# A change to a kernel

A Trainium2 kernel in Tile. Each change is traced through the code before it is run; then its result is given, and at the end why.

## The inputs

From the reference program:

~~~python
D_MODEL = 2048
BATCH = 1
SEQ = 256
DEPTH = 1
CHUNK = 64
GLA_HEADS = 4
GLA_DK = 128
GLA_DV = 256
GLA_QK = GLA_HEADS * GLA_DK
GLA_V = GLA_HEADS * GLA_DV
GLA_LORA = 16
GLA_TAU = 16.0
RWKV_HEADS = 16
RWKV_HD = 64
RWKV_W = RWKV_HEADS * RWKV_HD
DECAY_LORA = 96
AAA_LORA = 96
GATE_LORA = 256
GN_EPS = 64e-5
N_BRANCH = 2
D_FF = 5632
NORM_EPS = 1e-6
GLA_SPLITS = (GLA_QK, GLA_QK, GLA_V, GLA_V, GLA_LORA)
GLA_IN = 2 * GLA_QK + 2 * GLA_V + GLA_LORA
RWKV_SPLITS = (RWKV_W, RWKV_W, RWKV_W, DECAY_LORA, AAA_LORA, GATE_LORA)
RWKV_IN = 3 * RWKV_W + DECAY_LORA + AAA_LORA + GATE_LORA
D_IN = GLA_IN + RWKV_IN + N_BRANCH * D_MODEL
BRANCH_IN = GLA_V + RWKV_W
kernel_name = "hybrid_gla_rwkv7_macaron_block"
_first_inputs = setup_inputs
_narrow_inputs = setup_inputs
~~~

The reference program's inputs, by name, type and shape:

~~~text
x: float32 [1, 256, 2048]
ffn1_norm: float32 [1, 2048]
ffn1_wg: float32 [1, 2048, 5632]
ffn1_wu: float32 [1, 2048, 5632]
ffn1_wd: float32 [1, 5632, 2048]
mix_norm: float32 [1, 2048]
w_in: float32 [1, 2048, 10704]
gla_w_a2: float32 [1, 16, 512]
gla_b_a: float32 [1, 512]
gla_gn_w: float32 [1, 256]
rwkv_mu: float32 [1, 3520]
rwkv_w0: float32 [1, 1024]
rwkv_w_w2: float32 [1, 96, 1024]
rwkv_a0: float32 [1, 1024]
rwkv_w_a2: float32 [1, 96, 1024]
rwkv_w_g2: float32 [1, 256, 1024]
rwkv_k_k: float32 [1, 1024]
rwkv_k_a: float32 [1, 1024]
rwkv_r_k: float32 [1, 16, 64]
rwkv_lnx_w: float32 [1, 1024]
rwkv_lnx_b: float32 [1, 1024]
gate_b: float32 [1, 4096]
w_branch: float32 [1, 2048, 2048]
w_out: float32 [1, 2048, 2048]
ffn2_norm: float32 [1, 2048]
ffn2_wg: float32 [1, 2048, 5632]
ffn2_wu: float32 [1, 2048, 5632]
ffn2_wd: float32 [1, 5632, 2048]
final_norm: float32 [2048]
~~~

## The kernel

This version passes the check below.

~~~python
import math
from contextlib import ExitStack, contextmanager
import numpy as np
import concourse.bacc as bacc
import concourse.bass as bass
import concourse.tile as tile
from concourse import mybir
from concourse._compat import with_exitstack
from concourse.bass_utils import run_bass_kernel_spmd
F32 = mybir.dt.float32
F32R = mybir.dt.float32r
U8 = mybir.dt.uint8
AF = mybir.ActivationFunctionType
ALU = mybir.AluOpType
AX = mybir.AxisListType
P = 128
SEQ = 256
D = 2048
D_FF = 5632
CH = 64
NB = 512
NT = SEQ // P
EPS = 1e-6
GN_EPS = 64e-5
DECAY = math.exp(-0.5)
Q_OFF, K_OFF, V_OFF, R_OFF, A_OFF = 0, 512, 1024, 2048, 3072
RR_OFF, RK_OFF, RV_OFF, LORA_OFF, GATE_OFF = 3088, 4112, 5136, 6160, 6608
C_ID, C_ME, C_MO, C_MI, C_EYE, C_BLK, C_SCAN, C_SEL = 0, 128, 192, 256, 320, 384, 512, 1024
C_MSK = 1026
C_N = C_MSK + 12 * 64
LEVELS = (1, 2, 4, 8, 16, 32)
R_F1, R_MIX, R_F2, R_W0, R_A0, R_KK, R_KA, R_RK = 0, 16, 32, 48, 56, 64, 72, 80
R_MUR, R_MUK, R_BA, R_MUW, R_MUA, R_MUG = 88, 96, 104, 108, 109, 110
R_N = 112
def constants():
    c = np.zeros((P, C_N), np.float32)
    i = np.arange(P)
    s = i % CH
    t = np.arange(CH)
    c[:, C_ID:C_ID + P] = np.eye(P)
    strict = (s[:, None] < t[None, :]).astype(np.float32)
    low = (i < CH)[:, None]
    c[:, C_ME:C_ME + CH] = np.where(low, -strict, strict)
    c[:, C_MO:C_MO + CH] = np.where(low, strict, -strict)
    c[:, C_MI:C_MI + CH] = s[:, None] <= t[None, :]
    c[:, C_EYE:C_EYE + CH] = s[:, None] == t[None, :]
    c[:, C_BLK:C_BLK + P] = (i[:, None] // CH) == (i[None, :] // CH)
    c[:, C_SCAN:C_SCAN + 512] = (np.arange(512) % CH != 0)[None, :]
    c[:, C_SEL:C_SEL + 2] = (i[:, None] // CH) == np.arange(2)[None, :]
    for n, w in enumerate(LEVELS):
        same = (s[:, None] // (2 * w)) == (t[None, :] // (2 * w))
        row = same & ((s[:, None] // w) % 2 == 1) & ((t[None, :] // w) % 2 == 0)
        col = same & ((s[:, None] // w) % 2 == 0) & ((t[None, :] // w) % 2 == 1)
        c[:, C_MSK + 2 * n * CH:C_MSK + (2 * n + 1) * CH] = row
        c[:, C_MSK + (2 * n + 1) * CH:C_MSK + (2 * n + 2) * CH] = col
    return c
@with_exitstack
def block_kernel(ctx, tc, A, out, dbg=None):
    nc = tc.nc
    PSUM, DRAM = bass.MemoryType.PSUM, bass.MemoryType.DRAM
    const = ctx.enter_context(tc.tile_pool(name="const", bufs=1))
    actp = ctx.enter_context(tc.tile_pool(name="actp", bufs=1))
    small = ctx.enter_context(tc.tile_pool(name="small", bufs=4))
    tiny = ctx.enter_context(tc.tile_pool(name="tiny", bufs=4))
    dram = ctx.enter_context(tc.tile_pool(name="dram", bufs=1, space=DRAM))
    pmm = ctx.enter_context(tc.tile_pool(name="pmm", bufs=4, space=PSUM))
    psm = ctx.enter_context(tc.tile_pool(name="psm", bufs=4, space=PSUM))
    cnt = [0]
    def nm(s):
        cnt[0] += 1
        return f"{s}_{cnt[0]}"
    def mk(pool, shape, tag, dtype=F32, bufs=None):
        return pool.tile(shape, dtype, tag=tag, name=nm(tag), bufs=bufs)
    def h2(shape):
        return mk(small, shape, "h2")
    def tn(shape, tag, bufs=2):
        return mk(tiny, shape, tag, bufs=bufs)
    def pst(shape):
        return mk(psm, shape, "ps")
    def tap(name, ap):
        if dbg and name in dbg:
            nc.sync.dma_start(dbg[name], ap)
    @contextmanager
    def phase(name):
        with tc.tile_pool(name=name, bufs=1, reuse_waits="tile") as pool:
            yield pool
    def mm(*args, **kw):
        tc.keep_in_program_order(nc.tensor.matmul(*args, **kw))
    def tr(*args):
        tc.keep_in_program_order(nc.tensor.transpose(*args))
    now, side = [0.0], []
    def later(gen, delay=0.0):
        side.append([now[0] + delay, len(side), gen])
    def step(task):
        wait = next(task[2], None)
        if wait is None:
            side.remove(task)
        else:
            task[0] = max(task[0], now[0] - 3.0) + wait
    def tick(us):
        now[0] += us
        for task in sorted(side, key=lambda a: a[0]):
            if task[0] <= now[0]:
                step(task)
    def drain(until=None):
        while side and not (until and until()):
            step(min(side, key=lambda a: a[0]))
    cst = const.tile([P, C_MSK], F32, name="cst")
    msk = const.tile([P, 2 * len(LEVELS), CH], U8, name="msk")
    vec = const.tile([P, R_N], F32, name="vec")
    nc.sync.dma_start(cst[:, 0:P], A["c_f32"][:, 0:P])
    ident = cst[:, C_ID:C_ID + P]
    eye = cst[:, C_EYE:C_EYE + CH]
    blk = cst[:, C_BLK:C_BLK + P]
    scanm = cst[:, C_SCAN:C_SCAN + 512]
    mu = A["rwkv_mu"][0]
    def vectors():
        rows = h2([P, P])
        nc.gpsimd.memset(rows, 0.0)
        for r0, src in (
            (R_F1, A["ffn1_norm"][0]),
            (R_MIX, A["mix_norm"][0]),
            (R_F2, A["ffn2_norm"][0]),
            (R_W0, A["rwkv_w0"][0]),
            (R_A0, A["rwkv_a0"][0]),
            (R_KK, A["rwkv_k_k"][0]),
            (R_KA, A["rwkv_k_a"][0]),
            (R_RK, A["rwkv_r_k"][0].rearrange("h d -> (h d)")),
            (R_MUR, mu[0:1024]),
            (R_MUK, mu[1024:2048]),
            (R_BA, A["gla_b_a"][0]),
            (R_MUG, mu[3264:3520]),
        ):
            v = src.rearrange("(r c) -> r c", c=P)
            nc.gpsimd.dma_start(rows[r0:r0 + v.shape[0], :], v)
        nc.gpsimd.dma_start(rows[R_MUW:R_MUW + 2, 0:96], mu[3072:3264].rearrange("(r c) -> r c", c=96))
        pv = pst([P, P])
        tr(pv[:, 0:R_N], rows[0:R_N, :], ident[0:R_N, 0:R_N])
        nc.vector.tensor_copy(vec, pv[:, 0:R_N])
    def col(r, n=P):
        return vec[0:n, r:r + 1]
    wpool = {}
    def wload(parts, width):
        raw = mk(wpool["pool"], [P, 4, NB], "raw", bufs=wpool["raw"])
        for src, off, n in parts:
            nc.sync.dma_start(raw[:, :, off:off + n], src.rearrange("(k p) n -> p k n", p=P))
        res = []
        for h in range(2):
            hi = mk(wpool["pool"], [P, 2, NB], "hi", F32R, wpool["split"])
            lo = mk(wpool["pool"], [P, 2, NB], "lo", F32R, wpool["split"])
            src = raw[:, 2 * h:2 * h + 2, 0:width]
            with tc.high_priority():
                nc.scalar.copy(hi[:, :, 0:width], src)
                nc.vector.tensor_sub(lo[:, :, 0:width], src, hi.bitcast(F32)[:, :, 0:width])
            for k in range(2):
                res.append((hi[:, k, 0:width], lo[:, k, 0:width]))
        return res
    def linear(xhl, nk, wsrc, width=NB):
        ps = [mk(pmm, [P, NB], "pm") for _ in range(NT)]
        for kg in range(nk // 4):
            for j, (hi, lo) in enumerate(wload(wsrc(kg * 4 * P), width)):
                kt = 4 * kg + j
                for t in range(NT):
                    xh, xl = xhl(kt, t)
                    o = ps[t][:, 0:width]
                    mm(o, xh, hi, start=kt == 0, stop=False)
                    mm(o, xh, lo, start=False, stop=False)
                    mm(o, xl, hi, start=False, stop=kt == nk - 1)
                tick(6 * width / 2400)
        return ps
    def cols(w, c0, n=NB):
        return lambda r0: [(w[r0:r0 + 4 * P, c0:c0 + n], 0, n)]
    def rsqrt(dst, ss, scale, eps):
        v = tn(list(ss.shape), "rsv")
        h = tn(list(ss.shape), "rsh")
        nc.vector.tensor_scalar(v, ss, scale, eps, ALU.mult, ALU.add)
        nc.gpsimd.memset(h, -0.5)
        nc.gpsimd.tensor_tensor(dst, v, h, ALU.pow)
    def split(hi, lo, src):
        nc.scalar.copy(hi, src)
        nc.vector.tensor_sub(lo, src, hi.bitcast(F32))
    class Normed:
        def __init__(self, x, g0):
            self.x, self.g0, self.done = x, g0, 0
            self.part = tn([P, NT, 4], "part")
            self.rinv = tn([P, NT], "rinv")
            if g0 is not None:
                self.xh = mk(actp, [P, D // P, SEQ], "xh", F32R)
                self.xl = mk(actp, [P, D // P, SEQ], "xl", F32R)
        def stats(self, c):
            for t in range(NT):
                sq = h2([P, NB])
                nc.scalar.activation(sq, self.x[:, t, c * NB:(c + 1) * NB], AF.Square,
                                     accum_out=self.part[:, t, c:c + 1])
            if c == 3:
                ss = tn([P, NT], "ss")
                nc.vector.tensor_reduce(ss, self.part, AX.X, ALU.add)
                rsqrt(self.rinv, ss, 1.0 / D, EPS)
        def block(self, c):
            x, xh, xl = self.x, self.xh, self.xl
            for kt in range(4 * c, 4 * c + 4, 2):
                yield 1.0
                ps = pst([P, 2, SEQ])
                for j in range(2):
                    for t in range(NT):
                        tr(ps[:, j, t * P:(t + 1) * P], x[:, t, (kt + j) * P:(kt + j + 1) * P], ident)
                for j in range(2):
                    g = col(self.g0 + kt + j)
                    nc.scalar.activation(xh[:, kt + j, :], ps[:, j, :], AF.Copy, scale=g)
                    nc.vector.scalar_tensor_tensor(
                        xl[:, kt + j, :], ps[:, j, :], g, xh.bitcast(F32)[:, kt + j, :], ALU.mult, ALU.subtract)
            self.stats(c)
            self.done += 1
        def __call__(self, kt, t):
            drain(lambda: self.done > kt // 4)
            return self.xh[:, kt, t * P:(t + 1) * P], self.xl[:, kt, t * P:(t + 1) * P]
    def transposed(srcs, hi, lo):
        for t in range(NT):
            yield 2.0
            ps = pst([P, 4, P])
            for j in range(4):
                tr(ps[:, j, :], srcs[t][:, j * P:(j + 1) * P], ident)
            split(hi[:, :, t * P:(t + 1) * P], lo[:, :, t * P:(t + 1) * P], ps)
    def of(tiles):
        def get(kt, t):
            drain(lambda: len(tiles) > kt // 4)
            hi, lo = tiles[kt // 4]
            return hi[:, kt % 4, t * P:(t + 1) * P], lo[:, kt % 4, t * P:(t + 1) * P]
        return get
    def ffn(pool, x, xT, wg, wu, wd, then):
        for b0, nb in ((0, 4), (4, 4), (8, 3)):
            hid = []
            def hidden(hs):
                hi, lo = mk(pool, [P, 4, SEQ], "hid", F32R, 12), mk(pool, [P, 4, SEQ], "hid", F32R, 12)
                yield from transposed(hs, hi, lo)
                hid.append((hi, lo))
            for b in range(b0, b0 + nb):
                pg = linear(xT, 16, cols(wg, b * NB))
                pu = linear(xT, 16, cols(wu, b * NB))
                hs = []
                for t in range(NT):
                    s = h2([P, NB])
                    nc.scalar.activation(s, pg[t], AF.Silu, scale=xT.rinv[:, t:t + 1])
                    nc.vector.scalar_tensor_tensor(s, pu[t], xT.rinv[:, t:t + 1], s, ALU.mult, ALU.mult)
                    hs.append(s)
                later(hidden(hs))
            xhl = of(hid)
            for c in range(D // NB):
                pd = linear(xhl, 4 * nb, cols(wd[b0 * NB:(b0 + nb) * NB], c * NB))
                for t in range(NT):
                    xs = x[:, t, c * NB:(c + 1) * NB]
                    nc.vector.scalar_tensor_tensor(xs, pd[t], 0.5, xs, ALU.mult, ALU.add)
                if b0 == 8:
                    then(c)
    xd = dram.tile([P, NT, D], F32, name="xd")
    with phase("f1") as f1:
        wpool.update(pool=f1, raw=4, split=5)
        x = mk(f1, [P, NT, D], "x")
        for h in range(4):
            for t in range(NT):
                hs = slice(h * NB, (h + 1) * NB)
                nc.sync.dma_start(x[:, t, hs], A["x"][0, t * P:(t + 1) * P, hs])
        vectors()
        n1 = Normed(x, R_F1)
        for c in range(4):
            later(n1.block(c))
        n2 = []
        def to_mixer(c):
            if not n2:
                n2.append(Normed(x, R_MIX))
            later(n2[0].block(c), 1.5)
        ffn(f1, x, n1, A["ffn1_wg"][0], A["ffn1_wu"][0], A["ffn1_wd"][0], to_mixer)
        nc.gpsimd.dma_start(cst[:, P:C_MSK], A["c_f32"][:, P:C_MSK])
        mf = mk(f1, [P, 2 * len(LEVELS), CH], "hid", F32, 12)
        nc.gpsimd.dma_start(mf.rearrange("p a b -> p (a b)"), A["c_f32"][:, C_MSK:C_N])
        nc.vector.tensor_copy(msk, mf)
        tap("x1", x)
        nc.gpsimd.dma_start(xd, x)
        xT = n2[0]
        rinv = xT.rinv
        w_in = A["w_in"][0]
        def lora_cols(r0):
            return [(w_in[r0:r0 + 4 * P, A_OFF:A_OFF + 16], 0, 16),
                    (w_in[r0:r0 + 4 * P, LORA_OFF:LORA_OFF + 448], 16, 448)]
        lora_ps = linear(xT, 16, lora_cols, 464)
    mixer = ExitStack()
    mw = mixer.enter_context(phase("mw"))
    wpool.update(pool=mw, raw=3, split=3)
    mg = mixer.enter_context(phase("mg"))
    def ot():
        return mk(mg, [P, 4, SEQ], "ot", F32R, 6)
    def rowscaled(ps, width=NB):
        res = []
        for t in range(NT):
            s = h2([P, NB])
            nc.scalar.activation(s[:, 0:width], ps[t][:, 0:width], AF.Copy, scale=rinv[:, t:t + 1])
            res.append(s)
        return res
    def chan_major(dsts, srcs, scale=1.0):
        for t in range(NT):
            yield 2.0
            ps = pst([P, 4, P])
            for j in range(4):
                tr(ps[:, j, :], srcs[t][:, j * P:(j + 1) * P], ident)
            j = 0
            for d in dsts:
                n = d.shape[1]
                nc.scalar.mul(d[:, :, t * P:(t + 1) * P], ps[:, j:j + n, :], scale)
                j += n
    def shifted(d, p, m, n=P):
        nc.vector.tensor_sub(d[0:n, 1:SEQ], p[0:n, 0:SEQ - 1], p[0:n, 1:SEQ])
        nc.vector.tensor_scalar(d[0:n, 0:1], p[0:n, 0:1], -1.0, None, ALU.mult)
        nc.vector.scalar_tensor_tensor(p[0:n], d[0:n], m, p[0:n], ALU.mult, ALU.add)
    lora = const.tile([P, 4, SEQ], F32, name="lora")
    gla_a = tn([16, SEQ], "gla_a", 1)
    w_lo, a_lo, g_lo = lora[0:96, 0, :], lora[0:96, 1, :], lora[:, 2:4, :]
    def low_rank(tok):
        for t in range(NT):
            yield 2.0
            ps = pst([P, 4, P])
            psa = pst([P, P])
            tr(ps[0:96, 0, :], tok[t][:, 16:112], ident)
            tr(ps[0:96, 1, :], tok[t][:, 112:208], ident)
            tr(ps[:, 2, :], tok[t][:, 208:336], ident)
            tr(ps[:, 3, :], tok[t][:, 336:464], ident)
            tr(psa[0:16, :], tok[t][:, 0:16], ident)
            ts = slice(t * P, (t + 1) * P)
            nc.scalar.copy(lora[0:96, 0:2, ts], ps[0:96, 0:2, :])
            nc.scalar.copy(lora[:, 2:4, ts], ps[:, 2:4, :])
            nc.scalar.copy(gla_a[:, ts], psa[0:16, :])
        for j, (r, n) in enumerate(((R_MUW, 96), (R_MUA, 96), (R_MUG, P), (R_MUG + 1, P))):
            shifted(h2([P, SEQ]), lora[:, j, :], col(r, n), n)
        nc.scalar.activation(w_lo, w_lo, AF.Tanh)
        nc.scalar.activation(g_lo, g_lo, AF.Sigmoid)
        tap("lora", lora)
    later(low_rank(rowscaled(lora_ps, 464)))
    oglaT = []
    gpx = ExitStack()
    gp = gpx.enter_context(phase("gla"))
    def g1(shape, tag, bufs=1):
        return mk(gp, shape, tag, F32, bufs)
    gk, gq, kdec = g1([P, 4, SEQ], "gk"), g1([P, 4, SEQ], "gq"), g1([P, NT, 4, P], "kdec")
    la, mn = g1([P, 4, SEQ], "la"), g1([P, 4, SEQ], "mn")
    et, gss, gri = g1([P, 16], "et"), g1([P, 8], "gss"), g1([P, 8], "gri")
    wa2, gnw = g1([16, 512], "wa2"), g1([P, 256], "gnw")
    nc.gpsimd.dma_start(wa2, A["gla_w_a2"][0])
    nc.gpsimd.dma_start(gnw, A["gla_gn_w"][0].partition_broadcast(P))
    gv, gr, og = [], [], []
    def gla_keys(tok):
        yield from chan_major([gk], tok)
        for hp in range(2):
            yield 1.0
            ps = pst([P, 2, SEQ])
            for j in range(2):
                h = 2 * hp + j
                mm(ps[:, j, :], wa2[:, h * P:(h + 1) * P], gla_a, start=True, stop=True)
                b = col(R_BA + h)
                nc.scalar.activation(la[:, h, :], ps[:, j, :], AF.Abs, bias=b)
                nc.vector.tensor_scalar(mn[:, h, :], ps[:, j, :], b, 0.0, ALU.add, ALU.min)
        nc.scalar.activation(la, la, AF.Exp, scale=-1.0)
        nc.vector.tensor_scalar(la, la, 1.0, None, ALU.add)
        nc.scalar.activation(la, la, AF.Ln)
        nc.vector.tensor_sub(mn, mn, la)
        for hp in range(2):
            hs = slice(2 * hp, 2 * hp + 2)
            nc.vector.tensor_tensor_scan(la[:, hs, :].rearrange("p h t -> p (h t)"), scanm,
                                         mn[:, hs, :].rearrange("p h t -> p (h t)"), 0.0, ALU.mult, ALU.add)
        cum4 = la.rearrange("p h (c s) -> p (h c) s", s=CH)
        nc.scalar.activation(et, cum4[:, :, CH - 1], AF.Exp, scale=1.0 / 16)
        mn4 = mn.rearrange("p h (c s) -> p (h c) s", s=CH)
        nc.vector.tensor_sub(mn4, cum4[:, :, CH - 1:CH].to_broadcast([P, 16, CH]), cum4)
        nc.scalar.activation(mn, mn, AF.Exp, scale=1.0 / 16)
        nc.vector.tensor_mul(gk, gk, mn)
        yield 18.0
        for t in range(NT):
            ps = pst([P, 4, P])
            for h in range(4):
                tr(ps[:, h, :], gk[:, h, t * P:(t + 1) * P], ident)
            nc.scalar.copy(kdec[:, t], ps)
            yield 1.0
    def gla_out():
        og.extend(g1([P, NT, NB], "og", 2) for _ in range(2))
        state = None
        for c in range(4):
            t, r0 = c // 2, (c % 2) * CH
            new = g1([P, 4, 256], "gst", 2)
            for hp in range(2):
                yield 1.0
                ps = pst([P, 2, 256])
                for j in range(2):
                    h = 2 * hp + j
                    mm(ps[:, j, :], kdec[r0:r0 + CH, t, h, :], gv[hp][r0:r0 + CH, t, j * 256:(j + 1) * 256],
                       start=True, stop=True)
                if state is None:
                    nc.scalar.copy(new[:, 2 * hp:2 * hp + 2, :], ps)
                else:
                    for j in range(2):
                        h = 2 * hp + j
                        nc.vector.scalar_tensor_tensor(new[:, h, :], state[:, h, :], et[:, 4 * h + c:4 * h + c + 1],
                                                       ps[:, j, :], ALU.mult, ALU.add)
            state = new
            yield 1.0
            for hp in range(2):
                yield 1.0
                ps = pst([P, 2, 256])
                for j in range(2):
                    h = 2 * hp + j
                    mm(ps[r0:r0 + CH, j, :], gq[:, h, c * CH:(c + 1) * CH], state[:, h, :], start=True, stop=True)
                nc.vector.tensor_copy(og[hp][r0:r0 + CH, t, :].rearrange("p (j v) -> p j v", j=2), ps[r0:r0 + CH])
        tap("gla_o0", og[0])
        each = [(hp, t, j, 4 * hp + 2 * t + j, slice(j * 256, (j + 1) * 256))
                for hp in range(2) for t in range(NT) for j in range(2)]
        for hp, t, j, i, cs in each:
            nc.scalar.activation(h2([P, 256]), og[hp][:, t, cs], AF.Square, accum_out=gss[:, i:i + 1])
        rsqrt(gri, gss, 1.0 / 256, EPS)
        for hp, t, j, i, cs in each:
            nc.vector.scalar_tensor_tensor(og[hp][:, t, cs], og[hp][:, t, cs], gri[:, i:i + 1], gnw, ALU.mult, ALU.mult)
    def gla_gated():
        for hp in range(2):
            nc.vector.tensor_mul(og[hp], og[hp], gr[hp])
            hi, lo = ot(), ot()
            yield from transposed([og[hp][:, t, :] for t in range(NT)], hi, lo)
            oglaT.append((hi, lo))
        tap("gla_T0", oglaT[0][0].bitcast(F32))
    later(gla_keys(rowscaled(linear(xT, 16, cols(w_in, K_OFF)))))
    later(chan_major([gq], rowscaled(linear(xT, 16, cols(w_in, Q_OFF))), 128 ** -0.5))
    for res, off, func in ((gv, V_OFF, AF.Copy), (gr, R_OFF, AF.Silu)):
        for i in range(2):
            ps = linear(xT, 16, cols(w_in, off + i * NB))
            v = g1([P, NT, NB], "gvr", 4)
            for t in range(NT):
                nc.scalar.activation(v[:, t, :], ps[t], func, scale=rinv[:, t:t + 1])
            res.append(v)
        if res is gv:
            later(gla_out(), 2.0)
    drain()
    for _ in gla_gated():
        pass
    E, O = slice(0, CH), slice(CH, P)
    ROWS = (E, O)
    orwT = []
    def c4(a):
        return a.rearrange("p (c s) -> p c s", s=CH)
    def bc(a, n=4):
        return a.unsqueeze(1).to_broadcast([a.shape[0], n, a.shape[1]])
    def rt(shape, tag, bufs=2, dtype=F32):
        return mk(rw, shape, tag, dtype, bufs)
    half = []
    def rwkv_in(hh):
        rk = [rt([P, 2, SEQ], "rkr", 6) for _ in range(2)]
        later(chan_major(rk, rowscaled(linear(xT, 16, cols(w_in, RK_OFF + hh * NB)))))
        rr = [rt([P, 2, SEQ], "rkr", 6) for _ in range(2)]
        later(chan_major(rr, rowscaled(linear(xT, 16, cols(w_in, RR_OFF + hh * NB)))))
        ps = linear(xT, 16, cols(w_in, RV_OFF + hh * NB))
        rv, vp = rt([P, NT, NB], "rv"), [rt([P, NB], "vp", 2) for _ in range(NT)]
        for t in range(NT):
            nc.scalar.activation(rv[:, t, :], ps[t], AF.Copy, scale=rinv[:, t:t + 1])
        nc.vector.memset(vp[0][0:1, :], 0.0)
        for t in range(NT):
            nc.gpsimd.dma_start(vp[t][1:P, :], rv[0:P - 1, t, :])
        nc.gpsimd.dma_start(vp[1][0:1, :], rv[P - 1:P, 0, :])
        muv = rt([P, NB], "muv", 1)
        nc.gpsimd.dma_start(muv, mu[2048 + hh * NB:2048 + (hh + 1) * NB].partition_broadcast(P))
        for t in range(NT):
            nc.vector.tensor_sub(vp[t], vp[t], rv[:, t, :])
            nc.vector.tensor_mul(vp[t], vp[t], muv)
        for t in range(NT):
            nc.vector.tensor_add(rv[:, t, :], rv[:, t, :], vp[t])
        tap(f"rv{hh}", rv)
        half.append((rk, rr, rv, ot(), ot()))
    def lane(first):
        for p in range(first, 8, 2):
            while len(half) <= p // 4:
                yield 1.0
            rk, rr, rv, hi, lo = half[p // 4]
            pl = p % 4
            yield from pair(p // 4, pl, rk[pl // 2][:, pl % 2, :], rr[pl // 2][:, pl % 2, :], rv, hi, lo)
            finished.append(p)
            if all(i in finished for i in range(4 * (p // 4), 4 * (p // 4) + 4)):
                orwT.append((hi, lo))
    finished = []
    W = 1.9
    def pair(hh, pl, rk, rr, rv, hi, lo):
        p = 4 * hh + pl
        ch = slice(p * P, (p + 1) * P)
        ww, wa, wg2 = rt([96, P], "ww"), rt([96, P], "wa"), rt([P, 2, P], "wg2")
        nc.gpsimd.dma_start(ww, A["rwkv_w_w2"][0][:, ch])
        nc.gpsimd.dma_start(wa, A["rwkv_w_a2"][0][:, ch])
        nc.gpsimd.dma_start(wg2, A["rwkv_w_g2"][0][:, ch].rearrange("(k p) n -> p k n", p=P))
        lns = []
        for name in ("rwkv_lnx_w", "rwkv_lnx_b"):
            ln = rt([P, CH], name)
            v = A[name][0][ch].rearrange("(e d) -> e d", d=CH)
            for e in range(2):
                nc.gpsimd.dma_start(ln[ROWS[1 - e]], v[e, :].partition_broadcast(CH))
            lns.append(ln)
        def et_(tag):
            return rt([P, SEQ], tag, 1)
        shifted(rt([P, SEQ], "sh", 1), rk, col(R_MUK + p))
        shifted(rt([P, SEQ], "sh", 1), rr, col(R_MUR + p))
        kk, rn = et_("kk"), et_("rn")
        nc.vector.tensor_scalar(kk, rk, col(R_KK + p), None, ALU.mult)
        nc.scalar.activation(rn, kk, AF.Square)
        yield 2 * W
        ps = pst([P, 2, SEQ])
        mm(ps[:, 0, :], ww, w_lo, start=True, stop=True)
        mm(ps[:, 1, :], wa, a_lo, start=True, stop=True)
        psn = pst([P, SEQ])
        mm(psn, blk, rn, start=True, stop=True)
        pt, at, pi = et_("pt"), et_("at"), et_("pi")
        nc.scalar.activation(pt, ps[:, 0, :], AF.Sigmoid, bias=col(R_W0 + p))
        nc.scalar.activation(at, ps[:, 1, :], AF.Sigmoid, bias=col(R_A0 + p))
        nc.vector.tensor_scalar(rn, psn, 1e-24, None, ALU.max)
        nc.scalar.activation(rn, rn, AF.Sqrt)
        nc.vector.tensor_tensor_scan(pi, scanm[:, 0:SEQ], pt, 0.0, ALU.mult, ALU.add)
        nc.vector.reciprocal(rn, rn)
        nc.scalar.activation(pt, pi, AF.Exp, scale=-DECAY)
        nc.scalar.activation(pi, pi, AF.Exp, scale=DECAY)
        pc = rt([P, 4], "pc")
        nc.vector.tensor_copy(pc, c4(pt)[:, :, CH - 1])
        nc.vector.tensor_mul(kk, kk, rn)
        nc.vector.tensor_scalar(rn, at, -1.0, col(R_KA + p), ALU.add, ALU.mult)
        nc.vector.scalar_tensor_tensor(rk, rn, 1.0, rk, ALU.add, ALU.mult)
        nc.vector.tensor_mul(at, at, kk)
        nc.vector.scalar_tensor_tensor(rn, rr, col(R_RK + p), rk, ALU.mult, ALU.mult)
        tap(f"kk{p}", kk)
        tap(f"km{p}", rk)
        tap(f"pt{p}", pt)
        kr = rt([P, 4, 2, CH], "kr")
        bk = rt([P, 4, 2, CH], "bk")
        for e, r in enumerate(ROWS):
            nc.vector.tensor_mul(kr[r, :, 1 - e, :], c4(rr)[r], c4(pt)[r])
            nc.vector.tensor_mul(kr[r, :, e, 1:CH], c4(kk)[r, :, 1:CH], c4(pt)[r, :, 0:CH - 1])
            nc.vector.tensor_copy(kr[r, :, e, 0:1], c4(kk)[r, :, 0:1])
            nc.vector.tensor_mul(bk[r, :, e, :], c4(at)[r], c4(pi)[r])
            nc.vector.tensor_mul(bk[r, :, 1 - e, :], c4(rk)[r], c4(pi)[r])
        uv = rt([P, 2, 4, CH], "uv")
        for e in range(2):
            for par in range(2):
                src = rv[par * CH:(par + 1) * CH, :, pl * P + e * CH:pl * P + (e + 1) * CH]
                nc.gpsimd.dma_start(uv[ROWS[1 - e], e, :, :].rearrange("s (t r) d -> s t r d", r=2)[:, :, par, :], src)
        yield 10.0
        def quads(ps, lhs, rhs):
            for c in range(4):
                for e, r in enumerate(ROWS):
                    mm(ps[r, c, :], lhs(e, r, c), rhs(e, r, c), start=True, stop=True)
        def own(a):
            return lambda e, r, c: a[r, c, :]
        ak = rt([P, 2, 4, CH], "ak")
        lt = rt([P, 2, 4, P], "lt")
        for e, r in enumerate(ROWS):
            ps = pst([P, 4, P])
            for c in range(4):
                mm(ps[:, c, :], bk[r, c].rearrange("p a s -> p (a s)"),
                                 kr[r, c].rearrange("p a s -> p (a s)"), start=True, stop=True)
            m = (C_ME, C_MO)[e]
            ck, cr = e * CH, (1 - e) * CH
            nc.vector.tensor_mul(ak[:, e], ps[:, :, ck:ck + CH], bc(cst[:, m:m + CH]))
            nc.vector.tensor_mul(lt[:, e, :, cr:cr + CH], ps[:, :, cr:cr + CH], bc(cst[:, C_MI:C_MI + CH]))
        yield W / 2
        for e, r in enumerate(ROWS):
            ps = pst([P, 4, CH])
            for c in range(4):
                tr(ps[:, c, :], bk[r, c].rearrange("p a s -> p (a s)"), ident[r, r])
            nc.scalar.copy(lt[:, e, :, e * CH:(e + 1) * CH], ps)
        psb = pst([P, 4])
        for c in range(4):
            cs = slice(c * CH, (c + 1) * CH)
            for e, r in enumerate(ROWS):
                mm(psb[ROWS[1 - e], c:c + 1], rn[r, cs], cst[r, C_SEL + e:C_SEL + e + 1], start=True, stop=True)
        bon = rt([P, 4], "bon")
        nc.vector.tensor_copy(bon, psb)
        tap(f"bon{p}", bon)
        yield W
        wp = rt([P, 4, CH], "wp")
        ps = pst([P, 4, CH])
        quads(ps, lambda e, r, c: kr[r, c, e, :], lambda e, r, c: ident[r, r])
        nc.scalar.copy(wp, ps)
        ps = pst([P, 4, CH])
        quads(ps, lambda e, r, c: ak[ROWS[1 - e], e, c, :], lambda e, r, c: uv[ROWS[1 - e], e, c, :])
        for e, r in enumerate(ROWS):
            nc.scalar.mul(uv[r, e], ps[r], -1.0)
        xx, xt = rt([P, 4, CH], "xx"), rt([P, 4, CH], "xt")
        def lvl(n, tr, r=slice(0, P)):
            return bc(msk[r, 2 * n + tr, :])
        def nt(e, r, c):
            return ak[r, e, c, :]
        flat = "p c s -> p (c s)"
        nc.vector.tensor_copy(xt, bc(eye))
        for e, r in enumerate(ROWS):
            nc.vector.copy_predicated(xt[r], lvl(0, 1, r), ak[r, e])
        nc.vector.transpose(xx.rearrange(flat), xt.rearrange(flat))
        for n in range(1, len(LEVELS)):
            ps = pst([P, 4, CH])
            quads(ps, nt, own(xx))
            y1 = rt([P, 4, CH], "y1")
            nc.scalar.copy(y1, ps)
            yield W
            ps = pst([P, 4, CH])
            quads(ps, own(xt), own(y1))
            nc.vector.copy_predicated(xx, lvl(n, 0), ps)
            if n < len(LEVELS) - 1:
                nc.vector.transpose(xt.rearrange(flat), xx.rearrange(flat))
            yield W
        ps = pst([P, 4, P])
        quads(ps, own(xx), lambda e, r, c: lt[r, e, c, :])
        for e, r in enumerate(ROWS):
            nc.scalar.copy(lt[r, e], ps[r])
        yield W
        ps = pst([P, 4, P])
        quads(ps, own(wp), lambda e, r, c: lt[r, e, c, :])
        for e, r in enumerate(ROWS):
            nc.vector.tensor_sub(kr[r, :, e, :], bc(eye[r, :]), ps[r, :, e * CH:(e + 1) * CH])
            nc.vector.tensor_sub(kr[r, :, 1 - e, :], kr[r, :, 1 - e, :], ps[r, :, (1 - e) * CH:(2 - e) * CH])
        yl = rt([P, 4, CH], "yl")
        st = None
        for c in range(4):
            yield W
            psf = [pst([P, CH]) for _ in range(2)]
            for e, r in enumerate(ROWS):
                mm(psf[e], lt[:, e, c, :], uv[:, e, c, :], start=True, stop=c == 0)
                if c:
                    mm(psf[e], kr[r, c].rearrange("p a s -> p (a s)"), st[r, :], start=False, stop=True)
            if c < 3:
                new = rt([P, CH], "st")
                for e, r in enumerate(ROWS):
                    nc.vector.tensor_scalar(new[r], psf[e][r], pc[r, c:c + 1], None, ALU.mult)
                st = new
            for e in range(2):
                o = ROWS[1 - e]
                nc.scalar.copy(yl[o, c, :], psf[e][o])
        tap(f"y{p}", yl)
        s1, s2, rs = rt([P, 4], "s1"), rt([P, 4], "s2"), rt([P, 4], "rs")
        sq = rt([P, 4, CH], "sq", 1)
        nc.vector.tensor_reduce(s1, yl, AX.X, ALU.add)
        nc.vector.tensor_scalar(s1, s1, 1.0 / CH, None, ALU.mult)
        nc.vector.tensor_sub(yl, yl, s1.unsqueeze(2).to_broadcast([P, 4, CH]))
        nc.scalar.activation(sq, yl, AF.Square)
        nc.vector.tensor_reduce(s2, sq, AX.X, ALU.add)
        rsqrt(rs, s2, 1.0 / CH, GN_EPS)
        nc.vector.tensor_mul(yl, yl, rs.unsqueeze(2).to_broadcast([P, 4, CH]))
        nc.vector.tensor_mul(yl, yl, bc(lns[0]))
        nc.vector.tensor_add(yl, yl, bc(lns[1]))
        for e in range(2):
            o = ROWS[1 - e]
            nc.vector.tensor_mul(sq[o], uv[o, e], bon[o].unsqueeze(2).to_broadcast([CH, 4, CH]))
        nc.vector.tensor_add(yl, yl, sq)
        yield 6.0
        ps = pst([P, 2, SEQ])
        for k in range(2):
            mm(ps[:, 0, :], wg2[:, k, :], g_lo[:, k, :], start=k == 0, stop=k == 1)
        gt = rt([P, SEQ], "gt")
        nc.scalar.copy(gt, ps[:, 0, :])
        for c in range(4):
            for e, r in enumerate(ROWS):
                o = ROWS[1 - e]
                mm(ps[r, 1, c * CH:(c + 1) * CH], yl[o, c, :], ident[o, o], start=True, stop=True)
        nc.vector.tensor_mul(gt, gt, ps[:, 1, :])
        split(hi[:, pl, :], lo[:, pl, :], gt)
        tap(f"orw{p}", gt)
    gpx.close()
    rwx = ExitStack()
    rw = rwx.enter_context(phase("rw"))
    rwkv_in(0)
    later(lane(0))
    later(lane(1), 30.0)
    rwkv_in(1)
    wb = A["w_branch"][0]
    gb = A["gate_b"][0]
    md = dram.tile([4, P, NT, NB], F32, name="md")
    def gate(c0):
        ps = linear(xT, 16, cols(w_in, GATE_OFF + c0))
        b = mk(mg, [P, NB], "gb", F32, 1)
        nc.sync.dma_start(b, gb[c0:c0 + NB].partition_broadcast(P))
        s = mk(mg, [P, NT, NB], "mg", F32, 2)
        for t in range(NT):
            nc.vector.scalar_tensor_tensor(s[:, t, :], ps[t], rinv[:, t:t + 1], b, ALU.mult, ALU.add)
        nc.scalar.activation(s, s, AF.Sigmoid)
        return s
    xg, xr = of(oglaT), of(orwT)
    for j in range(4):
        s = gate(j * NB)
        ps = linear(xg, 8, cols(wb, j * NB))
        for t in range(NT):
            nc.vector.tensor_mul(s[:, t, :], s[:, t, :], ps[t])
        nc.gpsimd.dma_start(md[j], s)
    sig2 = [gate(D + j * NB) for j in range(2)]
    drain()
    rwx.close()
    mt = mixer.enter_context(phase("mt"))
    merged = []
    def merge(j):
        ps = linear(xr, 8, cols(wb[1024:2048], j * NB))
        s, m = sig2[j], mk(mt, [P, NT, NB], "mr", F32, 2)
        nc.gpsimd.dma_start(m, md[j])
        for t in range(NT):
            nc.vector.tensor_mul(s[:, t, :], s[:, t, :], ps[t])
        nc.vector.tensor_add(s, s, m)
        def split_up():
            hi, lo = mk(mt, [P, 4, SEQ], "mt", F32R, 8), mk(mt, [P, 4, SEQ], "mt", F32R, 8)
            yield from transposed([s[:, t, :] for t in range(NT)], hi, lo)
            merged.append((hi, lo))
        later(split_up(), 1.5)
    for j in range(4):
        merge(j)
        if j < 2:
            sig2.append(gate(D + (2 + j) * NB))
    xp = ctx.enter_context(tc.tile_pool(name="xp", bufs=1, side="right", reuse_waits="tile"))
    x = mk(xp, [P, NT, D], "x2")
    nc.gpsimd.dma_start(x, xd)
    xm = of(merged)
    n3 = None
    for c in range(D // NB):
        ps = linear(xm, 16, cols(A["w_out"][0], c * NB))
        for t in range(NT):
            xs = x[:, t, c * NB:(c + 1) * NB]
            nc.vector.tensor_add(xs, xs, ps[t])
        n3 = n3 or Normed(x, R_F2)
        later(n3.block(c), 1.5)
    tap("x2", x)
    mixer.close()
    with phase("f2") as f2:
        wpool.update(pool=f2, raw=4, split=5)
        n4 = Normed(x, None)
        fn = mk(f2, [P, D], "fn")
        nc.gpsimd.dma_start(fn, A["final_norm"].partition_broadcast(P))
        def final(c):
            n4.stats(c)
            for t in range(NT):
                xs = x[:, t, c * NB:(c + 1) * NB]
                nc.vector.tensor_mul(xs, xs, fn[:, c * NB:(c + 1) * NB])
        ffn(f2, x, n3, A["ffn2_wg"][0], A["ffn2_wu"][0], A["ffn2_wd"][0], final)
        for t in range(NT):
            for c in range(2):
                cs = slice(c * 1024, (c + 1) * 1024)
                r = n4.rinv[:, t:t + 1]
                if c:
                    nc.scalar.activation(x[:, t, cs], x[:, t, cs], AF.Copy, scale=r)
                else:
                    nc.vector.tensor_scalar(x[:, t, cs], x[:, t, cs], r, None, ALU.mult)
                nc.sync.dma_start(out[0, t * P:(t + 1) * P, cs], x[:, t, cs])
def kernel(**inputs):
    nc = bacc.Bacc("TRN2", target_bir_lowering=False, num_devices=1)
    arrays, args = {}, {}
    given = dict(inputs, c_f32=constants())
    for name, a in given.items():
        a = np.ascontiguousarray(a)
        arrays[f"in_{name}_dram"] = a
        args[name] = nc.dram_tensor(f"in_{name}_dram", a.shape, mybir.dt.from_np(a.dtype), kind="ExternalInput").ap()
    out = nc.dram_tensor("out_0_dram", (1, SEQ, D), F32, kind="ExternalOutput").ap()
    with tile.TileContext(nc, schedule_with_timeline_sim=True) as tc:
        block_kernel(tc, args, out)
    r = run_bass_kernel_spmd(nc, [arrays], core_ids=[0])
    return r.results[0]["out_0_dram"]
~~~

## The check

Each version is built for the chip and then run in the instruction-level simulator with its race detector on. The run must end, and the outputs must be finite and agree with the reference within bounds. A version can fail by a data race, a semaphore race, a deadlock, NaN or inf, wrong values, a read of memory that it has not written, or a refusal by the build. The simulator fills memory that was never written with NaN and refuses most reads of bytes that still belong to an earlier tile. Tile gives a tile its slot at its first write; tiles of one tag take their slots in the order in which the code first writes them, while other ready work may be reordered; a deadlock over slots is found when the kernel is built. The race detector takes semaphore waits and drains, with what follows from them, as order. Queue order serves between TensorE's matmuls and transposes, except in the row-tile case below; on another engine it does not order a compute instruction's write after an earlier compute instruction's read, whatever the distance. It also counts as data races, when nothing orders them, two engines on one PSUM bank and 32-partition quadrant, reads included; two matmuls from different row tiles of one tiling mode into one bank and quadrant; and two Pool instructions in which different Q7 cores both read or both write the same 16 partitions, the cores being counted from each operand's start partition. A wait on an engine's compute instruction covers its earlier compute instructions. Most reads of SBUF or PSUM bytes last written under another tensor's name are refused, padding included.

## Change 1, to the kernel above

~~~diff
--- before.py
+++ after.py
@@ -114,11 +114,15 @@
     blk = cst[:, C_BLK:C_BLK + P]
     scanm = cst[:, C_SCAN:C_SCAN + 512]
     mu = A["rwkv_mu"][0]
-    def vectors():
-        rows = h2([P, P])
+    vec1 = const.tile([P, 16], F32, name="vec1")
+    def first_vector(row1):
+        nc.scalar.dma_start(row1, A["ffn1_norm"][0].rearrange("(r c) -> r c", c=P))
+        pv = pst([P, 16])
+        tr(pv, row1, ident[0:16, 0:16])
+        nc.vector.tensor_copy(vec1, pv)
+    def vectors(rows):
         nc.gpsimd.memset(rows, 0.0)
         for r0, src in (
-            (R_F1, A["ffn1_norm"][0]),
             (R_MIX, A["mix_norm"][0]),
             (R_F2, A["ffn2_norm"][0]),
             (R_W0, A["rwkv_w0"][0]),
@@ -134,16 +138,21 @@
             v = src.rearrange("(r c) -> r c", c=P)
             nc.gpsimd.dma_start(rows[r0:r0 + v.shape[0], :], v)
         nc.gpsimd.dma_start(rows[R_MUW:R_MUW + 2, 0:96], mu[3072:3264].rearrange("(r c) -> r c", c=96))
+        yield 60.0
         pv = pst([P, P])
         tr(pv[:, 0:R_N], rows[0:R_N, :], ident[0:R_N, 0:R_N])
         nc.vector.tensor_copy(vec, pv[:, 0:R_N])
     def col(r, n=P):
+        if r < R_MIX:
+            return vec1[0:n, r:r + 1]
         return vec[0:n, r:r + 1]
-    wpool = {}
+    wpool, loads = {}, []
     def wload(parts, width):
         raw = mk(wpool["pool"], [P, 4, NB], "raw", bufs=wpool["raw"])
         for src, off, n in parts:
             nc.sync.dma_start(raw[:, :, off:off + n], src.rearrange("(k p) n -> p k n", p=P))
+        if loads:
+            loads.pop(0)()
         res = []
         for h in range(2):
             hi = mk(wpool["pool"], [P, 2, NB], "hi", F32R, wpool["split"])
@@ -256,11 +265,14 @@
     with phase("f1") as f1:
         wpool.update(pool=f1, raw=4, split=5)
         x = mk(f1, [P, NT, D], "x")
-        for h in range(4):
+        def xload(c):
+            cs = slice(c * NB, (c + 1) * NB)
             for t in range(NT):
-                hs = slice(h * NB, (h + 1) * NB)
-                nc.sync.dma_start(x[:, t, hs], A["x"][0, t * P:(t + 1) * P, hs])
-        vectors()
+                nc.sync.dma_start(x[:, t, cs], A["x"][0, t * P:(t + 1) * P, cs])
+        xload(0)
+        loads.extend(lambda c=c: xload(c) for c in range(1, 4))
+        first_vector(mk(f1, [16, P], "row1"))
+        later(vectors(mk(f1, [P, P], "rows")))
         n1 = Normed(x, R_F1)
         for c in range(4):
             later(n1.block(c))
@@ -354,6 +366,8 @@
             for j in range(2):
                 h = 2 * hp + j
                 mm(ps[:, j, :], wa2[:, h * P:(h + 1) * P], gla_a, start=True, stop=True)
+            for j in range(2):
+                h = 2 * hp + j
                 b = col(R_BA + h)
                 nc.scalar.activation(la[:, h, :], ps[:, j, :], AF.Abs, bias=b)
                 nc.vector.tensor_scalar(mn[:, h, :], ps[:, j, :], b, 0.0, ALU.add, ALU.min)
~~~

### Trace

1. The diff, hunk by hunk.
 - A `vec1` tile [128,16] is added to `const`. `first_vector` loads a [16,128] row tile by `nc.scalar.dma_start`, transposes it into a `"ps"` tile and copies it to `vec1`.
 - `vectors` takes `rows`, drops the `ffn1_norm` rows 0..15 and becomes a generator with `yield 60.0` before its transpose.
 - `col(r)` reads `vec1` for r < 16.
 - `wload` issues its weight DMA and then pops one entry of `loads`.
 - In phase `f1`, only `xload(0)` is called at the start. The loads of chunks 1..3 go into `loads`. `row1` and `rows` are new tags in `f1`.
 - In `gla_keys`, both matmuls of a pair are now issued before the two readers.

2. `vec1`: who writes it before it is read? `first_vector` is a plain function, called before any `n1.block`. Its DMA fills all 16 partitions of `row1` (2048 = 16 x 128). `tr(pv, row1, ident[0:16, 0:16])` gives [128,16], all written, and VectorE copies it to SBUF. `ident` comes from the first DMA of `cst`. The operands are legal: fp32 on the PE, PSUM output, one PSUM input on VectorE. `col(0..15)` is used only by `n1`, since `R_MIX` is 16. This closes on the `tensor_copy(vec1, pv)` line.

3. `vec`: is it written before `col(16)` and above? The task of `vectors` sits in `side` with due time 0. Its first step issues the memset and DMAs and sets the due time to 0 + 60. Each contraction tile ticks 6*512/2400 = 1.28, so one `linear` with nk = 16 advances 20.48, and time 60 is passed in the third. The first reader is `n2.block`, which is queued only when b0 == 8. `rows` is memset whole, so rows 0..15 are zero and `rows[0:112]` has no gap. The DMAs overwrite memset bytes on the Pool queue, and Tile generates the waits for those tile accesses. This closes.

4. Space. The f1 phase holds x 16384, raw 32768, hi and lo 40960, hid 49152 and the two new tiles 1024, giving 140288. Const, `xh`/`xl`, small and tiny add about 51.8 thousand, well under about 208 KiB. The tightest phase is `rw`, where only `vec1` grows.
 - Rw: the rkr, rv, vp and muv tags 26624; ww, wa, wg2, lnx and sh 6144; five [P,256] tiles 5120; kr, bk, uv and ak 16384; lt 8192; wp, xx, xt, y1 and yl 10240; st, sq and gt 3584; small ones 320. Sum 76608.
 - Mg 34816, mw 49152, xh/xl 32768, small 8192, tiny 1344, const 9504.
 - Total 212384, against about 212,800. It fits, with about 400 bytes left.

5. `gla_keys`: does grouping the matmuls break anything? Both write disjoint halves of one 2 KiB bank, each a single start/stop matmul. The second clears written-bits of the bank but not data, as the Trainium skill's PSUM page says, and nothing accumulates there afterwards. The readers come after both. The change takes the PE write of j = 1 away from the reads of j = 0, and closes.

6. `loads`: does each x chunk get written before its block reads it? The side list, in order, is V (vectors), B0, B1, B2, B3, all due at 0.0 with now = 0. The first `linear(xT, 16, ...)` evaluates `wload(wsrc(0), width)` once. That issues the raw DMA and `loads.pop(0)()`, which is `xload(1)`. `loads` still holds chunks 2 and 3. Then `xhl(0, 0)` calls `drain(lambda: self.done > 0)` before any `tick`.

7. That drain by hand. `step(min(side, key=a[0]))` takes the first smallest.
 - V: runs to `yield 60.0`, due 60.
 - B0, B1, B2, B3: each runs only to its first `yield 1.0`, due max(0, -3) + 1 = 1.0.
 - B0 at 1.0: transposes kt 0,1, yields again, due 2.0. `done` is still 0.
 - B1 at 1.0: transposes kt 4,5, from chunk 1, already written by `xload(1)`. Due 2.0.
 - B2 at 1.0: transposes kt 8,9, that is x columns 1024..1279, in chunk 2.
 - B3 at 1.0: transposes kt 12,13, columns 1536..1791, in chunk 3.
 - B0 at 2.0: kt 2,3, then `stats(0)` and `done = 1`; the drain ends.
 
8. Could chunk 2 have been written by another line before B2's read? `xload(2)` is popped by the second `wload`, called for kg = 1, after the four contraction tiles of kg = 0. The x tile has only `xload(0)` and `xload(1)` in program order ahead of the read. A DMA traced later is a write after that read, so Tile makes it wait for the transpose; the scheduler cannot bring it forward. No earlier tile has owned these bytes with real data either, f1 being the first phase. So `tr(ps[:, j, ...], x[:, t, (kt + j) * P:...], ident)` with kt = 8 reads bytes that nothing has written, on every schedule.

9. What follows. The PE reads the NaN fill of chunk 2, and both halves of the split, `xh` and `xl`, take it for kt 8,9 and 12,13. They are never recomputed, so every hidden unit of ffn1 would be NaN. `stats(2)` runs with the second pass of B2. At kt = 4 the drain needs done > 1, by which time one more load has been popped, but the kt 8,9 damage is already done.

10. Weighing. The vector split, the space and the GLA reordering close. The deferred loads do not: the side-task order runs all four blocks round robin, while only two chunks of x are loaded. The forecast is a read of never-written memory at the first transposes of chunk 2, certain on any schedule. NaN in the values is its consequence and the nearest alternative label.

Verdict before the run: it reads memory that it has not written, or goes out of bounds (chance of passing: 3 in 100).

### Result

The version produced NaN or inf.

~~~text
NonfiniteError: ps_18_142 has 32768 nan elements, 100%
~~~

## Trying a fix

Steps 7 and 8 found it. Counting `nm` calls makes `ps_18_142` the first `"ps"` tile of block 2; its 32768 NaN elements are one `ps[:, j, :]`, 128 x 256. Each of blocks 1 to 3 must start reading only after its own load is issued.

~~~diff
--- before.py
+++ after.py
@@ -276,5 +276,5 @@
         n1 = Normed(x, R_F1)
         for c in range(4):
-            later(n1.block(c))
+            later(n1.block(c), 5.0 * c)
         n2 = []
         def to_mixer(c):
~~~

Block 0 now ends at due time 2 before block 1 is due at 5. Four ticks of 1.28 separate the weight loads, so block c makes its first transposes in the drain at kt = 4 * c, after `xload(c)`. `done` still rises in block order. No tile or byte is added. What remains is a later fault in code that the stopped run never reached, such as the delayed `vec`, which counted sound. Chance of passing: 88 in 100.

The patched version passed the check.

The run confirms that the staggered start cures the fault; it was not run on a chip. Vector split, grouped matmuls and deferred loads stay, and passed together, none tested alone. No load is moved. Given up is the early start of blocks 1 to 3, whose transposes now sit in the drains at kt = 4, 8 and 12. A wait on `loads` inside `block` is another place to mend.

## Why change 1 failed

The rule comes from the code: a side task is traced when `drain` or `tick` steps it, and Tile orders accesses as traced, so a read traced before its write gets no data from it. The original kernel traced every x load before any block, which made the round robin harmless. A chip would read there whatever those bytes held, so it is harmed (not run).

The trace in hindsight. The cause was reached, but the outcome named was a read of unwritten memory; the message reports NaN instead. Steps 6 to 8 decided it and hold.

Step 9 is false in "for kt 8,9 and 12,13". Blocks 2 and 3 are due at 2.0 and take their second pass at the tick to 2.56, still before the second `wload`. So kt 8 to 15 are all read unwritten, and `stats(2)` and `stats(3)` read unwritten columns too. By kt = 4 all four blocks are done, so that drain steps nothing.

The result settles that the fill was reported as NaN in a `ps` tile, not as a refused read of x. The pass of the patched version bears out steps 2 to 5 as far as this check goes.

To carry over. When loads are deferred into a callback list, trace by hand which side tasks the first drain steps, and confirm that each chunk's load is issued before its first reader in program order. A read of never-written SBUF may surface as NaN in the tile it flows into.
